# A change to a kernel

A Trainium2 kernel in Tile. Each change is traced through the code before it is run; then its result is given, and at the end why.

## The inputs

From the reference program:

~~~python
D_MODEL = 1024
BATCH = 1
SEQ = 512
DEPTH = 1
HEAD_DIM = 64
MIX_WIDTH = D_MODEL
NSA_WIDTH = MIX_WIDTH // 2
DSA_WIDTH = MIX_WIDTH - NSA_WIDTH
NSA_HEADS = NSA_WIDTH // HEAD_DIM
NSA_KV_HEADS = 2
NSA_KV_W = NSA_KV_HEADS * HEAD_DIM
DSA_HEADS = DSA_WIDTH // HEAD_DIM
DSA_KV_HEADS = 2
DSA_KV_W = DSA_KV_HEADS * HEAD_DIM
IDX_HEADS = 4
IDX_DIM = 64
CMP_BLOCK = 32
CMP_STRIDE = 16
CMP_HIDDEN = 256
SEL_BLOCK = 64
SEL_TOPN = 16
WINDOW = 512
DSA_TOPK_MAX = 256
ROPE_THETA = 10000.0
EPS = 1e-6
Q_BLOCK = 128
SEL_Q_BLOCK = 64
NEG = -1e30
FORCE = 1e6
ATTN_SCALE = HEAD_DIM ** -0.5
IN_WIDTHS = (NSA_WIDTH, NSA_KV_W, NSA_KV_W, NSA_KV_W, NSA_KV_W, NSA_KV_W, NSA_KV_W,
             3 * NSA_HEADS, NSA_WIDTH,
             DSA_WIDTH, DSA_KV_W, DSA_KV_W, IDX_HEADS * IDX_DIM, IDX_DIM, IDX_HEADS, DSA_WIDTH)
IN_COLS = sum(IN_WIDTHS)
kernel_name = "hymba_nsa_dsa_hybrid_layer"
_drawn_inputs = setup_inputs
def setup_inputs(seed: int = 0) -> dict:
    key = jax.random.key(seed)
    k = jax.random.split(key, 18)
    L = DEPTH
    Dh = HEAD_DIM
    def nrm(kk, shape, scale):
        return jax.random.normal(kk, shape, jnp.float32) * scale
    def gain(kk, n):
        return 1.0 + 0.01 * jax.random.normal(kk, (L, n), jnp.float32)
    return {
        "x": nrm(k[0], (BATCH, SEQ, D_MODEL), 1.0),
        "norm_gain": gain(k[1], D_MODEL),
        "w_in": nrm(k[2], (L, D_MODEL, IN_COLS), D_MODEL ** -0.5),
        "nsa_q_gain": gain(k[3], Dh),
        "nsa_kc_gain": gain(k[4], Dh),
        "nsa_ks_gain": gain(k[5], Dh),
        "nsa_kw_gain": gain(k[6], Dh),
        "cmp_pe_k": nrm(k[7], (L, CMP_BLOCK, Dh), 0.1),
        "cmp_k_w1": nrm(k[8], (L, CMP_BLOCK * Dh, CMP_HIDDEN), (CMP_BLOCK * Dh) ** -0.5),
        "cmp_k_b1": nrm(k[9], (L, CMP_HIDDEN), 0.01),
        "cmp_k_w2": nrm(k[10], (L, CMP_HIDDEN, Dh), CMP_HIDDEN ** -0.5),
        "cmp_pe_v": nrm(k[11], (L, CMP_BLOCK, Dh), 0.1),
        "cmp_v_w1": nrm(k[12], (L, CMP_BLOCK * Dh, CMP_HIDDEN), (CMP_BLOCK * Dh) ** -0.5),
        "cmp_v_b1": nrm(k[13], (L, CMP_HIDDEN), 0.01),
        "cmp_v_w2": nrm(k[14], (L, CMP_HIDDEN, Dh), CMP_HIDDEN ** -0.5),
        "dsa_q_gain": gain(k[15], Dh),
        "dsa_k_gain": gain(k[16], Dh),
        "w_out": nrm(k[17], (L, MIX_WIDTH, D_MODEL), MIX_WIDTH ** -0.5),
    }
def setup_inputs(seed=0):
    import zlib
    import numpy as np
    out = dict(_drawn_inputs(seed))
    spreads = {}
    factors = {'norm_gain': 8.0,
     'nsa_q_gain': 8.0,
     'nsa_kc_gain': 32.863,
     'nsa_ks_gain': 8.0,
     'nsa_kw_gain': 8.0,
     'cmp_pe_k': 8.0,
     'cmp_k_b1': 30.566,
     'cmp_pe_v': 12.589,
     'cmp_v_b1': 64.0,
     'dsa_q_gain': 8.0,
     'dsa_k_gain': 8.0}
    for name, (base, spread) in spreads.items():
        noise = np.random.default_rng([zlib.crc32(name.encode()), seed]).standard_normal(out[name].shape)
        drawn = base * np.exp(spread * noise) if base else spread * noise
        out[name] = __import__('jax').numpy.asarray(drawn.astype(out[name].dtype))
    for name, factor in factors.items():
        out[name] = (out[name] * factor).astype(out[name].dtype)
    return out
~~~

## The kernel

This version passes the check below. Parts that the changes do not touch are left out, as marked.

~~~python
# ... lines 1 to 5 stand in the diff
from concourse._compat import with_exitstack
F32 = mybir.dt.float32
F32R = mybir.dt.float32r
BF16 = mybir.dt.bfloat16
I32 = mybir.dt.int32
AF = mybir.ActivationFunctionType
ALU = mybir.AluOpType
AX = mybir.AxisListType
S, D, HD = 512, 1024, 64
NT = S // 128
KB = D // 128
NEG = -1e30
EPS = 1e-6
SCALE = HD ** -0.5
TOPK = 128
# ... lines 21 to 40 left out
for _n, _r in CHUNKS:
    WCOLS[_n] = sum(b - a for a, b in _r)
# ... lines 43 to 45 left out
WMAX = max(n for name, n in WCOLS.items() if name != "I")
OUT_ORDER = [0, 1, 2, 3, 4, 5, 6, 7]
C_ID = 0
C_COS = 128
C_SIN = C_COS + NT * HD
C_TRI = C_SIN + NT * HD
C_CMASK = C_TRI + 128
C_VALID = C_CMASK + NT * 32
C_CCOS = C_VALID + 2
C_CSIN = C_CCOS + HD
C_TOT = C_CSIN + HD
# ... lines 57 to 70 stand in the diff
    PSUM = bass.MemoryType.PSUM
    const = ctx.enter_context(tc.tile_pool(name="const", bufs=1))
    wp = ctx.enter_context(tc.tile_pool(name="wp", bufs=2))
# ... lines 74 to 92 stand in the diff
        return psum.tile([128, 512], F32, tag=tag, name=name, bufs=BANKS[tag])
    arenas = {}
    for dt, n, nm in ((F32, ARENA, "arena"), (F32R, ARENA_R, "arena_r")):
        arenas[dt] = [const.tile([128, n], dt, tag=nm, name=nm), 0]
    def carve(shape, dt):
        n = 1
        for d in shape:
            n *= d
# ... lines 101 to 109 left out
        return v.rearrange("p (" + " ".join(names) + ") -> p " + " ".join(names), **dict(zip(names[:-1], shape[:-1])))
# ... lines 111 to 113 left out
    for part in ("hi", "lo"):
        hT[part] = const.tile([128, KB, S], F32R, tag="hT" + part, name="hT" + part)
    def load_raw(src, shape, name, where=None):
        tag, bufs = where or ("raw", RAWB)
        v = wp.tile(shape, F32, tag=tag, name=name, bufs=bufs)
        nc.sync.dma_start(v, src)
        return v
    lo_turn = [0]
    def split(raw, hi, lo, engine=None):
        nc.scalar.copy(hi, raw)
        if engine is None:
            lo_turn[0] += 1
# ... lines 126 to 132 stand in the diff
        lo = wp.tile([128, KB, WMAX], F32R, tag="wlo", name="wlo_" + name)
        src = win[:, WOFF[name]:WOFF[name] + KB * n].rearrange("p (k c) -> p k c", k=KB)
# ... lines 135 to 147 stand in the diff
        for k in range(KB):
            for a, b in ((hT["hi"], hi), (hT["hi"], lo), (hT["lo"], hi)):
                nc.tensor.matmul(out_ps, a[:, k, tsl], b[:, k, :],
                                 start=(k == 0 and b is hi and a is hT["hi"]),
                                 stop=(k == KB - 1 and a is hT["lo"]))
            yield 3 * COST * out_ps.shape[-1]
    def projT(out_ps, w, c0):
        hi, lo = w
        csl = slice(c0, c0 + 128)
        for k in range(KB):
            for a, b in ((hT["hi"], hi), (hT["lo"], hi), (hT["hi"], lo)):
                nc.tensor.matmul(out_ps, b[:, k, csl], a[:, k, :],
                                 start=(k == 0 and b is hi and a is hT["hi"]),
                                 stop=(k == KB - 1 and b is lo))
            yield 3 * COST * S
    def rsqrt(y, a, n, p=128, tag="nw", magic=MAGIC):
        yi = work.tile([128, 16], I32, tag=tag + "i", name=tag + "i", bufs=2)[:p, :n]
        t = work.tile([128, 16], F32, tag=tag + "t", name=tag + "t", bufs=2)[:p, :n]
        ah = work.tile([128, 16], F32, tag=tag + "a", name=tag + "a", bufs=2)[:p, :n]
        nc.vector.tensor_scalar(yi, a.bitcast(I32), 1, None, op0=ALU.logical_shift_right)
        nc.vector.tensor_scalar(yi, yi, -1.0, magic, op0=ALU.mult, op1=ALU.add)
        nc.vector.tensor_scalar(ah, a, -0.5, None, op0=ALU.mult)
        cur = yi.bitcast(F32)
        for _ in range(3):
            nc.vector.tensor_tensor(t, cur, cur, op=ALU.mult)
            nc.vector.tensor_tensor(t, t, ah, op=ALU.mult)
            nc.vector.scalar_tensor_tensor(y, t, 1.5, cur, op0=ALU.add, op1=ALU.mult)
            cur = y
    tri = carve([S + 384], BF16)
    nc.gpsimd.memset(tri, 0.0)
    warm = ps("O", "warm")
    for _ in range(WARM):
        nc.tensor.matmul(warm, tri[:, :128], tri[:, :S], start=True, stop=True)
# ... lines 181 to 183 left out
    hi = wp.tile([128, KB, 352], F32R, tag="whiI", name="whi_I", bufs=1)[:, :, :nI]
    lo = wp.tile([128, KB, 352], F32R, tag="wloI", name="wlo_I", bufs=1)[:, :, :nI]
    src = win[:, WOFF["I"]:WOFF["I"] + KB * nI].rearrange("p (k c) -> p k c", k=KB)
    sqs = work.tile([128, 2, S], F32, tag="sqs", name="sqs", bufs=1)
    Ips = [ps("mm" if t < 2 else "S", f"I_{t}") for t in range(NT)]
    NI = [92 if t == 0 else nI for t in range(NT)]
    def squares(xraw, k0, k1):
        for k in range(k0, k1):
            r = xraw[:, k - k0, :]
            sq = sqs[:, k % 2, :]
            if k >= 2:
                sq = work.tile([128, S], F32, tag="sqx", name="sqx", bufs=2)
# ... lines 196 to 199 left out
            if k >= 2:
                (nc.gpsimd if k % 2 else nc.vector).tensor_tensor(sqs[:, k % 2, :], sqs[:, k % 2, :], sq, op=ALU.add)
    for k0, k1 in ((0, 1), (1, 2), (2, 4), (4, 6), (6, 8)):
        sl = slice(k0, k1)
        xraw = load_raw(xT[:, sl, :], [128, k1 - k0, S], f"xT{k0}", where=("four", 4))
        raw = load_raw(src[:, sl, :], [128, k1 - k0, nI], f"raw_I{k0}", where=("raw", RAWB))
        for k in range(k0, k1):
            r = xraw[:, k - k0, :]
            nc.scalar.activation(hT["hi"][:, k, :], r, AF.Copy, scale=ngt[:, k:k + 1])
            nc.vector.scalar_tensor_tensor(hT["lo"][:, k, :], r, ngt[:, k:k + 1],
                                           hT["hi"][:, k, :].bitcast(F32), op0=ALU.mult, op1=ALU.subtract)
            split(raw[:, k - k0, :], hi[:, k, :], lo[:, k, :], nc.gpsimd if k in (1, 3, 5) else nc.vector)
            for a, b in ((hT["hi"], hi), (hT["lo"], hi), (hT["hi"], lo)):
                for t in range(NT):
                    nc.tensor.matmul(Ips[t][:, :NI[t]], a[:, k, t * 128:(t + 1) * 128], b[:, k, :NI[t]],
                                     start=(k == 0 and b is hi and a is hT["hi"]), stop=(k == KB - 1 and b is lo))
# ... lines 216 to 221 left out
    def x_stats():
# ... lines 223 to 226 left out
        nc.vector.tensor_scalar(vx, ssx[:, :NT], 1.0 / D, EPS, op0=ALU.mult, op1=ALU.add)
# ... lines 228 to 231 left out
    cs = carve([C_TOT], F32)
    nc.sync.dma_start(cs, cst)
    ident = cs[:, C_ID:C_ID + 128]
    cosd = cs[:, C_COS:C_COS + NT * HD].rearrange("p (t d) -> p t d", t=NT)
    sind = cs[:, C_SIN:C_SIN + NT * HD].rearrange("p (t d) -> p t d", t=NT)
    nc.gpsimd.tensor_copy(tri[:, S - 128:S], cs[:, C_TRI:C_TRI + 128])
    cmask = cs[:, C_CMASK:C_CMASK + NT * 32].rearrange("p (t c) -> p t c", t=NT)
    valid = cs[:, C_VALID:C_VALID + 1]
# ... lines 240 to 246 stand in the diff
        gn = gain(j, name)
        c = work.tile([128, NT, HD], F32, tag="tabc", name="tabc_" + name, bufs=2)
        s = work.tile([128, NT, HD], F32, tag="tabs", name="tabs_" + name, bufs=2)
        nc.gpsimd.tensor_tensor(c, cosd, gn[:, :, :HD].to_broadcast([128, NT, HD]), op=ALU.mult)
        nc.gpsimd.tensor_tensor(s, sind, gn[:, :, HD:].to_broadcast([128, NT, HD]), op=ALU.mult)
        return c, s
    def swap(ap):
        return ap.rearrange("p h (a d) -> p h a d", a=2)[:, :, ::-1, :]
    def rope(dst, src_ps, nh, ct, st, p=128, add=None, tag="rt", wide=4):
        t1 = work.tile([128, wide, HD], F32, tag=tag + "1", name=tag + "1", bufs=RTB if tag == "rt" else 1)[:p, :nh, :]
        t2 = work.tile([128, wide, HD], F32, tag=tag + "2", name=tag + "2", bufs=RTB if tag == "rt" else 1)[:p, :nh, :]
        v = src_ps.rearrange("p (h d) -> p h d", h=nh)
        nc.vector.tensor_tensor(t1, v, ct, op=ALU.mult)
        nc.vector.tensor_tensor(t2.rearrange("p h (a d) -> p h a d", a=2), swap(v),
                                st.rearrange("p h (a d) -> p h a d", a=2), op=ALU.mult)
        (add or nc.gpsimd).tensor_tensor(dst, t1, t2, op=ALU.add)
    def sumsq(ss, src_ps, nh):
        for h in range(nh):
            sq = work.tile([128, HD], F32, tag="sq", name="sq", bufs=1)
# ... lines 266 to 271 left out
    def norm_scale(R, ss, nh):
        a = work.tile([128, NT, 4], F32, tag="na", name="na", bufs=2)[:, :, :nh]
        y = work.tile([128, 16], F32, tag="ny", name="ny", bufs=2)[:, :NT * nh]
        af = work.tile([128, 16], F32, tag="naf", name="naf", bufs=2)[:, :NT * nh]
        af3 = af.rearrange("p (t h) -> p t h", t=NT)
        nc.vector.tensor_scalar(a, ss, 1.0 / HD, None, op0=ALU.mult)
        nc.vector.tensor_tensor(af3, a, epsv[:, :, None].to_broadcast([128, NT, nh]), op=ALU.add)
        rsqrt(y, af, NT * nh)
        y3 = y.rearrange("p (t h) -> p t h", t=NT)
        for t in reversed(range(NT)):
            nc.gpsimd.tensor_tensor(R[:, t], R[:, t], y3[:, t, :, None].to_broadcast([128, nh, HD]), op=ALU.mult)
    def norm_of(y, ss, nh):
        af = work.tile([128, 16], F32, tag="naf", name="naf", bufs=2)
        nc.vector.tensor_tensor(af.rearrange("p (t h) -> p t h", t=NT), ss, epsh[:, :, None].to_broadcast([128, NT, nh]),
                                op=ALU.add)
        rsqrt(y.rearrange("p t h -> p (t h)"), af, NT * nh, magic=MAGIC - 2.0 ** 31)
    def kstack(dst, R, h0, nh, back=False):
# ... lines 289 to 292 left out
        for g in range(nh):
            src_ = p[g * HD:(g + 1) * HD, :]
            nc.scalar.copy(dst[g][0:64], src_)
            nc.vector.tensor_tensor(dst[g][64:128], src_, dst[g][0:64].bitcast(F32), op=ALU.subtract)
    qbufs = []
    for i in range(2):
        qb = carve([2, 4, 128], F32R)
        nc.gpsimd.memset(qb[64:128, 1].bitcast(F32), 0.0)
        qbufs.append(qb)
    qcount = [0]
    def qstack(R, t):
        p = ps("S", "qT_ps")
# ... lines 305 to 310 left out
        for o in range(2):
            src_ = pv[o * 64:(o + 1) * 64]
            nc.scalar.copy(qv[0:64, 0, :, o, :], src_)
            nc.vector.tensor_tensor(qv[0:64, 1, :, o, :], src_, qv[0:64, 0, :, o, :].bitcast(F32), op=ALU.subtract)
            nc.scalar.copy(qv[64:128, 0, :, o, :], src_)
        return q
    ridx = b8.tile([128, NT, 5, HD], F32, tag="ridx", name="ridx")
    rest = work.tile([128, NT, 28], F32, tag="rest", name="rest", bufs=1)
    for t in (0, 1, 2, 3):
        p = Ips[t]
        rope(ridx[:, t, 4:5], p[:, :64], 1, cosd[:, t:t + 1, :], sind[:, t:t + 1, :], add=nc.vector)
        nc.scalar.copy(rest[:, t], p[:, 64:92])
        if t:
# ... lines 324 to 330 stand in the diff
    if True:
        rb = rstd[:, :, None]
        nc.gpsimd.tensor_tensor(ridx[:, :, 4], ridx[:, :, 4], rb.to_broadcast([128, NT, HD]), op=ALU.mult)
        nc.vector.tensor_tensor(wi, rest[:, :, :4], rb.to_broadcast([128, NT, 4]), op=ALU.mult)
        nc.vector.scalar_tensor_tensor(wi, wi, 0.5, rb.to_broadcast([128, NT, 4]), op0=ALU.mult, op1=ALU.mult)
        nc.gpsimd.tensor_tensor(rest[:, :, 4:], rest[:, :, 4:], rb.to_broadcast([128, NT, 24]), op=ALU.mult)
        for t in range(NT):
            nc.scalar.activation(gate[:, t], rest[:, t, 4:].rearrange("p (g r b) -> p g b r", g=2, b=3), AF.Tanh, scale=0.5)
        nc.vector.tensor_scalar(gate, gate, 0.25, 0.25, op0=ALU.mult, op1=ALU.add)
    kdi = b8.tile([128, 3, S], F32R, tag="kdi", name="kdi")
    mbias = {0: tri[:, S - 128:S]}
    scores = b8.tile([128, 1152], F32, tag="scores", name="scores")
    masks = b8.tile([128, 1152], BF16, tag="masks", name="masks")
    def indexer():
        kstack([kdi[:, 2, :]], ridx, 4, 1)
        yield 0.4
        nq = qstack(ridx, 3)
        yield 0.2 + PAUSE
        for i in (3, 2, 1):
            n = 128 * (i + 1)
            q, nq = nq, qstack(ridx, i - 1) if i > 1 else None
            yield 0.2
            s0 = 64 * i * (i + 1) - 128
            sc = scores[:, s0:s0 + n]
            for h in range(4):
                p = ps("S", f"idx{i}{h}")
                nc.tensor.matmul(p[:, :n], q[:, 0, h, :], kdi[:, 2, :n], start=True, stop=False)
                nc.tensor.matmul(p[:, :n], q[:, 1, h, :], kdi[:, 2, :n], start=False, stop=True)
                rl = work.tile([128, S], F32, tag="rl", name=f"rl{i}{h}", bufs=2)[:, :n]
                nc.scalar.activation(rl, p[:, :n], AF.Relu, scale=SCALE)
                if h == 0:
                    nc.vector.tensor_scalar(sc, rl, wi[:, i, 0:1], None, op0=ALU.mult)
# ... lines 363 to 383 stand in the diff
    nc.sync.dma_start(b1r, b1.rearrange("(o a) b -> o a b", o=1).partition_broadcast(64))
    w2t = carve([2, 2, HD], F32)
    nc.sync.dma_start(w2t, w2)
    gkc = gain(5, "kc")
    vall = carve([NT * 4 + 2, 2, HD], F32R)
    vsw = vall[:, :NT * 4].rearrange("p (t b) s d -> p t b s d", t=NT)
    vcs = vall[:, NT * 4:]
    kn = [b8.tile([128, 2 * S + 32], F32R, tag=f"kn{g}", name=f"kn{g}") for g in range(2)]
    K_CMP, K_SEL = S, S + 32
    diag = carve([4, 128], BF16)
    nc.gpsimd.memset(diag, 0.0)
    for h in range(4):
        nc.gpsimd.memset(diag[32 * h:32 * h + 32, h], 1.0)
    w1t = {}
    FSs = {}
    def load_w1(kv):
# ... lines 400 to 415 stand in the diff
            rr = rrow.rearrange("p (m a) -> p a m", a=2)
            for g in range(2):
                for a in range(2):
                    nc.vector.tensor_tensor(kt2[64 * a:64 * a + 64, g, :], pp[64 * g:64 * g + 64, a, :],
                                            rr[64 * a:64 * a + 64, a, :], op=ALU.mult)
            FF = b8.tile([128, 16, 2, 32], F32, tag="FF", name="FF")
            FS = b8.tile([128, 16, 2, 64], F32R, tag=f"FS{kv}", name=f"FS{kv}")
            nc.gpsimd.memset(FF[:, :, :, NCMP:], 0.0)
            for g in range(2):
                for half in range(2):
                    js = slice(8 * half, 8 * half + 8)
                    src_ = kt2[:, g, 8 * half:8 * half + 8 * NCMP].rearrange("p (c j) -> p j c", j=8)
                    nc.gpsimd.tensor_tensor(FF[:, js, g, :NCMP], src_,
# ... lines 429 to 435 stand in the diff
        scr = work.tile([64, 2, 256], F32, tag="t2k", name="scr", bufs=2)
        u, th = scr[:, 0], scr[:, 1]
        hid = ps("O", f"hid{kv}")
        for jj in range(16):
            f = FS[:, jj].rearrange("p a c -> p (a c)")
            for x in range(2):
                nc.tensor.matmul(hid[:, :256], f, w1t[kv, jj // 2][x][:, jj % 2],
                                 start=(jj == 0 and x == 0), stop=(jj == 15 and x == 1))
            if jj % 2:
                yield 0.43
        nc.scalar.copy(th, hid[64:128, :256])
        nc.vector.tensor_tensor(u, hid[:64, :256], b1r[:, kv], op=ALU.add)
        nc.vector.tensor_tensor(u, u, th, op=ALU.add)
        nc.scalar.activation(th, u, AF.Tanh, scale=0.5)
        nc.vector.scalar_tensor_tensor(u, th, 1.0, u, op0=ALU.add, op1=ALU.mult)
        FSs[kv] = (hid, u)
    def hidden1(kv):
        hid, u = FSs[kv]
# ... lines 454 to 456 left out
        rep = 4 if kv else 1
        uT = work.tile([128, 512], F32, tag="uT", name="uT", bufs=1)[:, :128 * rep]
# ... lines 459 to 461 left out
        FSs[kv] = (hid, uT)
        yield 0.2
    def hidden2(kv):
        hid, uT = FSs[kv]
        if kv:
            for g in range(2):
                for half in range(2):
                    nc.tensor.matmul(hid[:, 384 + 64 * g:448 + 64 * g], uT[:, half, g].rearrange("p r c -> p (r c)"),
                                     w2t[:, kv, half], start=(half == 0), stop=(half == 1))
        else:
            c2 = hid[:64, 384:448]
            for half in range(2):
                nc.tensor.matmul(c2, uT[:, half].rearrange("p g r c -> p (g r c)"), w2t[:, kv, half],
                                 start=(half == 0), stop=(half == 1))
        yield 0.4
        if kv == 0:
            kscr = work.tile([128, 512], F32, tag="t2k", name="kscr", bufs=2)[:64]
# ... lines 479 to 481 left out
            ss = work.tile([64, 1], F32, tag="kss", name="kss", bufs=1)
            y = work.tile([64, 1], F32, tag="ky", name="ky", bufs=1)
            nc.scalar.activation(sq, kc, AF.Square, accum_out=ss)
            nc.vector.tensor_scalar(ss, ss, 1.0 / HD, EPS, op0=ALU.mult, op1=ALU.add)
            rsqrt(y, ss, 1, p=64, tag="nk")
            cg = kscr[:, 128:256].rearrange("p (a b) -> p a b", a=2)
            nc.gpsimd.tensor_tensor(cg[:, 0], ccos, gkc[:64, 0, :HD], op=ALU.mult)
            nc.gpsimd.tensor_tensor(cg[:, 1], csin, gkc[:64, 0, HD:], op=ALU.mult)
            kr = kscr[:, 256:320].rearrange("p (a b) -> p a b", a=1)
            rope(kr, kc, 1, cg[:, 0:1], cg[:, 1:2], p=64, tag="rk", wide=1)
# ... lines 492 to 494 left out
        else:
            for g in range(2):
                c2 = hid[:, 384 + 64 * g:448 + 64 * g]
                nc.scalar.activation(vcs[:, g, 0], c2, AF.Copy, scale=0.5)
                nc.vector.scalar_tensor_tensor(vcs[:, g, 1], c2, 0.5, vcs[:, g, 0].bitcast(F32),
                                               op0=ALU.mult, op1=ALU.subtract)
    def hidden3():
        kp = ps("S", "kc_ps")[:64, :64]
        nc.tensor.transpose(kp, FSs["kr"], ident[:64, :64])
        for g in range(2):
# ... lines 505 to 507 left out
            nc.vector.tensor_tensor(dst[64:128], src_, dst[0:64].bitcast(F32), op=ALU.subtract)
        yield 0.1
# ... lines 510 to 512 left out
        rope(R[:, t], p, nh, tab[0][:, t:t + 1, :].to_broadcast([128, nh, HD]),
             tab[1][:, t:t + 1, :].to_broadcast([128, nh, HD]))
    def values_of(p, t, dst):
        src_ = p.rearrange("p (c d) -> p c d", d=HD)
        nc.scalar.activation(dst[:, :, 0, :], src_, AF.Copy, scale=rstd[:, t:t + 1])
        nc.vector.scalar_tensor_tensor(dst[:, :, 1, :], src_, rstd[:, t:t + 1], dst[:, :, 0, :].bitcast(F32),
                                       op0=ALU.mult, op1=ALU.subtract)
    def chunk(name, evac, done=None, first=None, after=()):
        if first:
# ... lines 522 to 531 stand in the diff
            if t in after:
                yield from after[t]
    def sums(name):
        return work.tile([128, NT, 4], F32, tag="ss", name="ss_" + name, bufs=3)
    def b1_first():
        queue_chunk("B2")
        load_w1(0)
        ST["kb_raw"] = [work.tile([128, NT, 2, HD], F32, tag="m2", name=f"kb_raw{b}", bufs=2) for b in range(2)]
        ST["ss_kb"] = [sums(f"kb{b}")[:, :, :2] for b in range(2)]
# ... lines 541 to 547 left out
    def kb_stack():
        for b in range(2):
            kstack([k[:, 0:S] if b else k[:, K_SEL:] for k in kn], ST["kb_raw"][b], 0, 2, back=bool(b))
            yield 0.4
    vd = carve([NT, 2, 2, HD], F32R)
    def e_first():
        ST["kd_raw"] = work.tile([128, NT, 2, HD], F32, tag="m2", name="kd_raw", bufs=2)
# ... lines 555 to 559 left out
    def kd_stack():
        kstack([kdi[:, 0, :], kdi[:, 1, :]], ST["kd_raw"], 0, 2)
        yield 0.4
    Rs = {}
    rs = {(key, g): carve([NT, 4], F32) for key in "qd" for g in range(2)}
    def queries(name, key, j, g, nxt, after=()):
        def first():
            if nxt:
                queue_chunk(nxt)
            if g == 0:
                ST["tab" + key] = tables(j, key)
            Rs[key, g] = b8.tile([128, NT, 4, HD], F32, tag=f"R_{key}{g}", name=f"R_{key}{g}")
            ST["ss" + name] = sums(name)
        return chunk(name, lambda p, t: heads_of(p, ST["ss" + name], t, Rs[key, g], 4, ST["tab" + key]),
                     lambda: norm_of(rs[key, g], ST["ss" + name], 4), first, after)
    zs = []
    def zchunk(j, nxt):
        if nxt:
            queue_chunk(nxt)
        if j % 2 == 0:
            zs.append(b8.tile([128, 4, S], F32, tag=f"z{j // 2}", name=f"z{j // 2}"))
# ... lines 581 to 596 stand in the diff
        n = src_.shape[-1]
        if h == 0:
            tag, bufs = ("pc", AHEAD + 1) if n == 32 else ("P0", 4) if u.name[:2] == "n0" else ("P", AHEAD + 1)
            u.P = work.tile([128, 4, n], F32, tag=tag, name="P_" + u.name, bufs=bufs)
            u.m = work.tile([128, 4], F32, tag="m", name="m", bufs=8)
            u.l = work.tile([128, 4], F32, tag="l", name="l", bufs=8)
        P, m, l = u.P, u.m, u.l
        nc.vector.tensor_tensor_reduce(P[:, h], src_, mask, u.r[:, h:h + 1], 3e38, op0=ALU.add, op1=ALU.min,
                                       accum_out=m[:, h:h + 1])
        nc.scalar.activation(P[:, h], P[:, h], AF.Exp, bias=m[:, h:h + 1], scale=-1.0, accum_out=l[:, h:h + 1])
        if h == 3:
            nc.vector.reciprocal(l, l)
            if u.gate is not None:
                nc.vector.tensor_tensor(l, l, u.gate, op=ALU.mult)
            if u.valid is not None:
# ... lines 612 to 620 left out
    def softmax_steps(k, parts):
        u = parts[0][0]
        n = k.shape[-1]
        for h in range(4):
            p = ps("S", "s_" + u.name)[:, :n]
            scores_of(p, u.q[0], h, k)
            for v, cols, mask in parts:
                softmax_of(v, h, p[:, cols], mask)
            yield 2 * COST * n
    def compressed_steps(u, k, mask):
        p = ps("S", "sc_" + u.name)
        for h in range(4):
            scores_of(p[:, 32 * h:32 * h + 32], u.q[0], h, k)
        for h in range(4):
            softmax_of(u, h, p[:, 32 * h:32 * h + 32], mask)
        yield 0.86
    def transposed(u, j, parts):
        p = ps("T", "T_" + u.name)
        ph = work.tile([128, 512], F32R, tag="pth", name="pth", bufs=TBUFS)
        pl = work.tile([128, 512], F32R, tag="ptl", name="ptl", bufs=TBUFS)
        if u.b == 2:
            nc.tensor.transpose(p[:, :128], u.P.rearrange("p h c -> p (h c)"), ident)
            pd = work.tile([128, 4, 128], F32, tag="t2k", name="pd", bufs=2)
# ... lines 644 to 646 left out
            nc.gpsimd.tensor_tensor(pl, pd, ph.bitcast(F32), op=ALU.subtract)
        else:
# ... lines 649 to 651 left out
            nc.vector.tensor_tensor(pl, p, ph.bitcast(F32), op=ALU.subtract)
        parts.append((u, j, ph, pl))
    def times_values(u, j, *parts):
# ... lines 655 to 657 left out
        end = u.last and j == len(u.v) - 1
        for x, pp in enumerate(parts):
            nc.tensor.matmul(o, u.v[j], pp, start=(u.first and j == 0 and x == 0), stop=(end and x == 1))
        if end:
            if u.dst is None:
                u.dst = work.tile([128, 2, 128], F32, tag="od", name="od_" + u.name, bufs=2)
# ... lines 664 to 666 left out
        return end
    def pv_steps(u, parts):
        for j in range(len(u.v) if u else LAG):
            if u:
                transposed(u, j, parts)
                yield 0.43
            if len(parts) > LAG or not u:
                blk = parts.pop(0)
                end = times_values(*blk)
                yield 0.43
                if end:
                    yield blk[0]
    def combine(o, dst):
        tmp = work.tile([128, 2, 128], F32, tag="ot", name="ot", bufs=2)
# ... lines 681 to 684 left out
        nc.gpsimd.tensor_tensor(dst, dst, tmp, op=ALU.add)
    on = b8.tile([128, NT, 2, 2, 128], F32, tag="on", name="on")
    od = {}
    def units_of(kind, i, g, done):
# ... lines 689 to 691 left out
        order = (1, 2, 0) if kind == "n" else (0,)
        for b in order:
# ... lines 694 to 698 left out
            u.first = b == order[0]
            u.last = b == order[-1]
            u.kind = kind
            u.r = rs["q" if kind == "n" else "d", g][:, i]
            u.newq = (kind, i, g) if u.first else None
            u.gate = gate[:, i, g, b, :] if kind == "n" else None
            u.valid = valid if u.b and i == 0 else None
            u.S = lambda: ()
            res.append(u)
# ... lines 708 to 714 stand in the diff
        uw.v = [pair(vsw[:, i - j, 2 + g]) for j in range(i + 1)]
        uc.v = [pair(vcs[:, g])]
        k, w0 = kn[g], S - n
        sel = lambda c: (us, slice(c, c + n), tri[:, S - n:S])
        win_ = (uw, slice(0, n), tri[:, S - 128:S - 128 + n])
        cmp = lambda c: (uc, slice(c, c + 32), cmask[:, i, :])
        if i == 0:
            us.S = lambda: softmax_steps(k[:, w0:K_SEL + n], [sel(n + 32), win_, cmp(n)])
        else:
            uw.S = lambda: softmax_steps(k[:, w0:S], [win_])
            if i < 3:
                us.S = lambda: softmax_steps(k[:, K_CMP:K_SEL + n], [sel(32), cmp(0)])
            else:
                us.S = lambda: softmax_steps(k[:, K_SEL:], [sel(0)])
                uc.S = lambda: compressed_steps(uc, k[:, K_CMP:K_SEL], cmask[:, i, :])
        return res
    def q_steps(u):
        if u.newq:
            kind, i, g = u.newq
            u.q[0] = qstack(Rs["q" if kind == "n" else "d", g], i)
            yield 0.2
    def interleave(a, b, na, nb):
        x = y = 0
        a, b = iter(a), iter(b)
        while True:
            if b is not None and (a is None or y * na <= x * nb):
# ... lines 741 to 743 left out
            if it is None:
                return
            try:
                yield next(it)
                if it is a:
# ... lines 749 to 751 left out
            except StopIteration:
                if it is a:
# ... lines 754 to 756 left out
                if a is None and b is None:
                    return
    def attention(units):
# ... lines 760 to 762 left out
        for k, u in enumerate(units):
            ahead.setdefault(max(k - (2 if u.kind == "n" else 1), 0), []).append(u)
        for k in range(-AHEAD, len(units) + 1):
            s = [q_steps(u) for u in ahead.get(k + AHEAD, ())]
            u, v = at(k), at(k + AHEAD)
            if v:
                s.append(v.S())
            pv = pv_steps(u, parts) if k >= 0 else ()
            yield from interleave(pv, itertools.chain(*s), 2 * len(u.v) if u else 1, 5)
    wo = {}
    mxs = {}
    def load_wout(ks):
        def piece(k, hi, lo):
            for c in range(2):
                csl = slice(c * 512, c * 512 + 512)
                raw = load_raw(wout[:, k:k + 1, csl], [128, 1, 512], f"wor{k}{c}")
                if c < WDVE:
                    nc.vector.tensor_copy(hi[:, csl], raw[:, 0, :])
                    nc.gpsimd.tensor_tensor(lo[:, csl], raw[:, 0, :], hi[:, csl].bitcast(F32), op=ALU.subtract)
                else:
                    split(raw[:, 0, :], hi[:, csl], lo[:, csl], nc.vector if c else nc.gpsimd)
            wo[k] = (hi, lo)
        if ks[0] < 4:
            hi = wp.tile([128, 2, D], F32R, tag="whi", name=f"wohi{ks[0]}")
            lo = wp.tile([128, 2, D], F32R, tag="wlo", name=f"wolo{ks[0]}")
        else:
            hi = const.tile([128, 4, D], F32R, tag="hThi", name="wohi")
            lo = const.tile([128, 4, D], F32R, tag="hTlo", name="wolo")
        for x, k in enumerate(ks):
            piece(k, hi[:, x], lo[:, x])
    def mix(half, i, g):
# ... lines 794 to 801 left out
        nc.vector.tensor_tensor(m[:, 1], o, m[:, 0].bitcast(F32), op=ALU.subtract)
        for k in range(2):
            mxs[i, 4 * half + 2 * g + k] = (m[:, 0, k], m[:, 1, k])
    outs = {}
    def out_half(i, half):
        isl = slice(i * 128, (i + 1) * 128)
        if half == 0:
            outs[i] = [ps("mm", f"out{i}{c}") for c in range(2)]
            outs[i, "x"] = [load_raw(x[isl, c * 512:c * 512 + 512], [128, 512], f"xres{i}{c}", where=("t2k", 2))
                            for c in range(2)]
        for c in range(2):
            csl = slice(c * 512, (c + 1) * 512)
            p = outs[i][c]
            for k in range(4 * half, 4 * half + 4):
                hi, lo = wo[k]
                mx = mxs[i, k]
                for a, b in ((mx[0], hi), (mx[0], lo), (mx[1], hi)):
                    nc.tensor.matmul(p, a, b[:, csl], start=(k == 0 and b is hi and a is mx[0]),
                                     stop=(k == 7 and a is mx[1]))
                yield 3 * COST * 512
            if half:
                xr = outs[i, "x"][c]
                nc.vector.tensor_tensor(xr, p, xr, op=ALU.add)
                nc.sync.dma_start(out[isl, csl], xr)
    def weave(att, until, fill, ratio, extra=0.0, lead=0.0):
        att = iter(att)
        jobs = itertools.chain.from_iterable(fill)
        def run(credit):
            while credit > 0:
# ... lines 831 to 837 stand in the diff
        for c in att:
            if isinstance(c, Unit):
# ... lines 840 to 846 stand in the diff
        def g():
            f(*a)
            return
            yield
        return g()
    nothing = lambda: None
    weave((), None, [chunk_C(0)], 1.0)
# ... lines 854 to 860 stand in the diff
        hidden(0),
        kb_stack(),
        call(load_w1, 1),
        queries("Q1", "q", 0, 0, "Q2", {0: hidden1(0), 1: hidden2(0)}),
        hidden(1),
    ], 1.0)
    units = []
    for g in range(2):
# ... lines 869 to 888 left out
        call(load_wout, [2, 3]),
        call(load_wout, [4, 5, 6, 7]),
    ], RA, X2)
    for g in range(2):
        mix(0, 3, g)
    weave(att, "d310", [out_half(3, 0)], 0.0, X3)
    for i in (2, 1, 0):
        for g in range(2):
# ... lines 897 to 902 stand in the diff
        return np.ascontiguousarray(a.reshape(a.shape[0] // 128, 128, -1).transpose(1, 0, 2))
    x = np.asarray(inp["x"])[0]
    w_in = np.asarray(inp["w_in"])[0]
    chunks = []
    for _, r in CHUNKS:
        chunks.append(tile_k(np.concatenate([w_in[:, a:b] for a, b in r], axis=1)).reshape(128, -1))
    w_out = np.asarray(inp["w_out"])[0]
    names = ["nsa_q_gain", "nsa_ks_gain", "nsa_kw_gain", "dsa_q_gain", "dsa_k_gain", "nsa_kc_gain"]
    gains = []
    for n in names:
        g = np.asarray(inp[n])[0]
        gains.append(np.concatenate([g, g[32:], g[:32]]))
# ... lines 915 to 917 left out
    w2 = [tile_k(np.asarray(inp[n])[0]) for n in ("cmp_k_w2", "cmp_v_w2")]
    return {
# ... lines 920 to 927 left out
        "w2": np.ascontiguousarray(np.stack(w2, axis=1)),
# ... lines 929 to 931 left out
def _constants():
    import numpy as np
    half = HD // 2
    inv = (np.float32(10000.0) ** (-np.arange(half, dtype=np.float32) / np.float32(half))).astype(np.float32)
    def tab(pos):
        ang = pos.astype(np.float32)[:, None] * inv[None, :]
        c, s = np.cos(ang), np.sin(ang)
        return np.concatenate([c, c], 1), np.concatenate([-s, s], 1)
    c = np.zeros((128, C_TOT), np.float32)
# ... lines 941 to 945 left out
    c[:, C_TRI:C_TRI + 128] = np.where(q[None, :] <= q[:, None], 0.0, NEG)
# ... lines 947 to 949 left out
    c[:, C_CMASK:C_CMASK + NT * 32] = np.where(ok, 0.0, NEG).reshape(NT, 128, 32).transpose(1, 0, 2).reshape(128, -1)
# ... lines 951 to 956 left out
_INS = ["xT", "x", "ng", "win", "gains", "peT", "w1", "b1", "w2", "wout", "cst"]
def kernel(**inputs):
    import concourse.bacc as _bacc
    import concourse.tile as _tile
    from concourse.bass_utils import run_bass_kernel_spmd as _run
# ... lines 962 to 964 left out
    for name in _INS:
        a = lay[name]
        arrays[f"in_{name}_dram"] = a
        args.append(nc.dram_tensor(f"in_{name}_dram", a.shape, mybir.dt.from_np(a.dtype), kind="ExternalInput").ap())
# ... lines 969 to 973 left out
~~~

## The check

Each version is built for the chip and then run in the instruction-level simulator with its race detector on. The run must end, and the outputs must be finite and agree with the reference within bounds. A version can fail by a data race, a semaphore race, a deadlock, NaN or inf, wrong values, a read of memory that it has not written, or a refusal by the build. The simulator fills memory that was never written with NaN and refuses most reads of bytes that still belong to an earlier tile. Tile gives a tile its slot at its first write; tiles of one tag take their slots in the order in which the code first writes them, while other ready work may be reordered; a deadlock over slots is found when the kernel is built.

## Change 1, to the kernel above

~~~diff
--- before.py
+++ after.py
@@ -1,5 +1,6 @@
 import itertools
-from contextlib import ExitStack, nullcontext
+from collections import defaultdict
+from contextlib import ExitStack
 import concourse.bass as bass
 import concourse.tile as tile
 from concourse import mybir
@@ -57,14 +58,143 @@
 ARENA = 2760
 ARENA_R = 5376
 WARM = 9
-TOPK_PACE = 3.0
 RTB = 4
 COST = 1 / 2400
 TBUFS, AHEAD, LAG = 3, 3, 2
 WDVE, WMOD = 1, 5
+R0, X0, L0 = 1.0, 0.5, 2.0
+W1MOD, FSP, ZPOOL = 5, 0, 0
 RA, X1, X2, X3, X4 = 0.2, 0.32, 0.4, 0.5, 0.2
 PAUSE, LEAD, RAWB, W1B = 2.0, 5.0, 6, 8
 MAGIC = float(0x5F3759DF)
+LATENCY = {
+    ("PE", "DVE"): 197, ("PE", "Activation"): 198, ("PE", "Pool"): 200,
+    ("DVE", "PE"): 205, ("DVE", "DVE"): 127, ("DVE", "Activation"): 128, ("DVE", "Pool"): 156,
+    ("Activation", "PE"): 262, ("Activation", "DVE"): 35, ("Activation", "Activation"): 260, ("Activation", "Pool"): 160,
+    ("Pool", "PE"): 145, ("Pool", "DVE"): 75, ("Pool", "Activation"): 80, ("Pool", "Pool"): 97,
+    ("SP", "PE"): 900, ("SP", "DVE"): 950, ("SP", "Activation"): 900, ("SP", "Pool"): 950,
+}
+URGENT, SOON = 300, 600
+def set_order(tc):
+    insts = [i for i in tc.nc.cur_bb.bb.instructions if hasattr(i, "outs") and len(list(i.outs))]
+    count = len(insts)
+    eng = [str(i.engine).split(".")[-1] for i in insts]
+    before = [set() for _ in insts]
+    def aps(i):
+        return [(w, ap) for w, l in ((False, i.ins), (True, i.outs)) for ap in l if hasattr(ap, "bass_ap")]
+    def free(ap):
+        n = 1
+        for _, d in list(ap.ap)[1:]:
+            n *= d
+        return n
+    def cost(i, e):
+        acc = aps(i)
+        n = max(free(ap) for _, ap in acc)
+        ins = [ap for w, ap in acc if not w]
+        bank = any(bass.MemoryType.PSUM in str(ap.bass_ap.tensor.space) for ap in ins if hasattr(ap.bass_ap.tensor, "space"))
+        if e == "SP":
+            return 450, 128 * n * 4 / 360
+        if e == "PE":
+            wide = len(ins) > 1 and str(ins[0].dtype).endswith("float32") and not i.is_transpose
+            return max(107, n * (4 if wide else 1) / 2.4), 0
+        if e == "Activation":
+            return (50 if bank else 93) + 0.834 * n + 93 * (len(ins) - 1) + 93 * (len(list(i.outs)) - 1), 0
+        small = sum(free(ap) == 1 for ap in ins)
+        if e == "DVE":
+            return 69 + 61 * small + (0.521 if len(ins) - small < 2 and not bank else 1.041) * n, 0
+        return 161 + 83 * small + (0.834 if len(ins) - small < 2 else 2.06) * n, 0
+    seen, used, ring = {}, {}, {}
+    last_pe = None
+    for k, i in enumerate(insts):
+        acc = []
+        for w, ap in aps(i):
+            t = ap.bass_ap.tensor
+            dims = list(ap.ap)
+            row, size = dims[0][0], 2 if str(ap.dtype).endswith("16") else 4
+            p0, off = divmod(ap.bass_ap.offset, row) if row else (0, ap.bass_ap.offset)
+            end = off + sum((n - 1) * abs(st) for st, n in dims[1:]) + 1
+            acc.append((t.name, bass.MemoryType.PSUM in str(getattr(t, "space", "")), w, p0, p0 + dims[0][1], off * size, end * size))
+            if getattr(t, "tag", None):
+                u = used.setdefault(t.name, [])
+                if not u:
+                    ring.setdefault(t.tag, (t.tag_meta.bufs, []))[1].append(t.name)
+                if not u or u[-1] != k:
+                    u.append(k)
+        for name, bank, w, p0, p1, a, b in acc:
+            for j, w2, q0, q1, c, d in seen.get(name, ()):
+                if a < d and c < b and (bank or (w or w2) and p0 < q1 and q0 < p1):
+                    before[k].add(j)
+        for name, bank, w, p0, p1, a, b in acc:
+            l = seen.setdefault(name, [])
+            if w and not bank:
+                l[:] = [x for x in l if x[0] == k or not (p0 <= x[2] and x[3] <= p1 and a <= x[4] and x[5] <= b)]
+            l.append((k, w, p0, p1, a, b))
+        if eng[k] == "PE":
+            if last_pe is not None:
+                before[k].add(last_pe)
+            last_pe = k
+    for bufs, names in ring.values():
+        names.sort(key=lambda name: int(name.rsplit("_", 1)[1]))
+        for x, name in enumerate(names):
+            u = used[name]
+            for k in u[1:]:
+                before[k].add(u[0])
+            if x:
+                before[u[0]].add(used[names[x - 1]][0])
+            if x >= bufs:
+                for k in u:
+                    before[k].update(used[names[x - bufs]])
+    after = [[] for _ in insts]
+    for k in range(count):
+        before[k].discard(k)
+        for j in before[k]:
+            after[j].append(k)
+    costs = [cost(i, e) for i, e in zip(insts, eng)]
+    def gap(j, k):
+        return 0 if eng[j] == eng[k] == "PE" else LATENCY.get((eng[j], eng[k]), 120)
+    left = [len(b) for b in before]
+    topo = [k for k in range(count) if not left[k]]
+    for k in topo:
+        for q in after[k]:
+            left[q] -= 1
+            if not left[q]:
+                topo.append(q)
+    assert len(topo) == count
+    latest = [0.0] * count
+    for k in reversed(topo):
+        latest[k] = min((latest[q] - gap(k, q) for q in after[k]), default=0.0) - sum(costs[k])
+    left = [len(b) for b in before]
+    ready = [0.0] * count
+    idle = defaultdict(float)
+    waiting = defaultdict(list)
+    for k in range(count):
+        if not left[k]:
+            waiting[eng[k]].append(k)
+    order = defaultdict(list)
+    for _ in range(count):
+        now, e = min((max(idle[e], min(ready[k] for k in l)), e) for e, l in waiting.items() if l)
+        l = waiting[e]
+        k = min((k for k in l if ready[k] <= now), key=lambda k: latest[k])
+        u = min((q for q in l if now < ready[q] < now + min(SOON, costs[k][0])), key=lambda q: latest[q], default=None)
+        if u is not None and latest[u] + URGENT < latest[k]:
+            k = min((q for q in l if ready[q] <= now and now + costs[q][0] <= ready[u] + 50),
+                    key=lambda q: latest[q], default=u)
+        l.remove(k)
+        end = max(idle[e], ready[k]) + costs[k][0]
+        idle[e] = end
+        if e == "SP":
+            end = max(end + 650, idle["transfers"]) + costs[k][1]
+            idle["transfers"] = end
+        order[e].append(k)
+        for q in after[k]:
+            left[q] -= 1
+            ready[q] = max(ready[q], end + gap(k, q))
+            if not left[q]:
+                waiting[eng[q]].append(q)
+    for e in ("DVE", "Activation", "Pool", "SP"):
+        for j, k in zip(order[e], order[e][1:]):
+            tc.add_manual_dep(insts[k], insts[j].name, mybir.DependencyInfo(
+                mybir.DependencyClass.NoSync, mybir.DependencyReason.DATA), reason="set_order")
 @with_exitstack
 def tile_hybrid_layer(ctx, tc, xT, x, ng, win, gains, peT, w1, b1, w2, wout, cst, out):
     nc = tc.nc
@@ -74,19 +204,6 @@
     b8 = ctx.enter_context(tc.tile_pool(name="b8", bufs=1))
     work = ctx.enter_context(tc.tile_pool(name="work", bufs=2))
     psum = ctx.enter_context(tc.tile_pool(name="psum", bufs=2, space=PSUM))
-    def behind(engine):
-        ins = next((i for i in reversed(nc.cur_bb.bb.instructions) if i.engine == engine), None)
-        return tc.issue_after(ins) if ins is not None else nullcontext()
-    spare = []
-    clock = [0.0, 0.0]
-    def spend(c):
-        clock[0] += c
-        while spare and clock[1] < clock[0]:
-            with behind(mybir.EngineType.DVE):
-                if next(spare[0], None) is None:
-                    spare.pop(0)
-            clock[1] += TOPK_PACE
-        clock[1] = max(clock[0], clock[1])
     ctx.enter_context(tc.manual_schedule(engines={mybir.EngineType.PE}))
     BANKS = {"mm": 2, "S": 2, "T": 2, "O": 2}
     def ps(tag, name):
@@ -126,7 +243,6 @@
             engine = nc.vector if lo_turn[0] % WMOD == 0 else nc.gpsimd
         engine.tensor_tensor(lo, raw, hi.bitcast(F32), op=ALU.subtract)
     W = {}
-    pieces = []
     def queue_chunk(name):
         n = WCOLS[name]
         hi = wp.tile([128, KB, WMAX], F32R, tag="whi", name="whi_" + name)
@@ -135,13 +251,8 @@
         for i in range(4):
             sl = slice(2 * i, 2 * i + 2)
             raw = load_raw(src[:, sl, :], [128, 2, n], f"raw_{name}{i}")
-            pieces.append((raw, hi[:, sl, :n], lo[:, sl, :n]))
+            split(raw, hi[:, sl, :n], lo[:, sl, :n])
         W[name] = (hi[:, :, :n], lo[:, :, :n])
-    def next_piece(n=1, paced=True):
-        for _ in range(n):
-            if pieces:
-                with behind(mybir.EngineType.Activation) if paced else nullcontext():
-                    split(*pieces.pop(0))
     def proj(out_ps, w, t):
         hi, lo = w
         tsl = slice(t * 128, (t + 1) * 128)
@@ -240,7 +351,7 @@
     ccos = cs[:64, C_CCOS:C_CCOS + HD]
     csin = cs[:64, C_CSIN:C_CSIN + HD]
     def gain(j, name):
-        gn = work.tile([128, 1, 2 * HD], F32, tag="gn", name="gn_" + name, bufs=2)
+        gn = work.tile([128, 1, 2 * HD], F32, tag="gkc" if j == 5 else "gn", name="gn_" + name, bufs=2)
         nc.sync.dma_start(gn, gains[j:j + 1, :].partition_broadcast(128))
         return gn
     def tables(j, name):
@@ -324,7 +435,6 @@
             rope(ridx[:, t, :4], p[:, 92:348], 4, cosd[:, t:t + 1, :].to_broadcast([128, 4, HD]),
                  sind[:, t:t + 1, :].to_broadcast([128, 4, HD]), add=nc.vector)
     queue_chunk("C")
-    next_piece(4, False)
     queue_chunk("B1")
     wi = carve([NT, 4], F32)
     gate = carve([NT, 2, 3, 4], F32)
@@ -363,21 +473,13 @@
                 else:
                     nc.vector.scalar_tensor_tensor(sc, rl, wi[:, i, h:h + 1], sc, op0=ALU.mult, op1=ALU.add)
                 yield 2 * COST * n
-            spare.append(largest(i, sc, masks[:, s0:s0 + n]))
-    def bias_of(i):
-        while i not in mbias:
-            if next(spare[0], None) is None:
-                spare.pop(0)
-        return mbias[i]
-    def largest(i, sc, mask):
-        nc.vector.tensor_tensor(sc[:, -128:], sc[:, -128:], tri[:, S - 128:S], op=ALU.add)
-        m8 = work.tile([128, 8], F32, tag="m8", name="m8", bufs=1)
-        for _ in range(TOPK // 8):
-            nc.vector.max(m8, sc)
-            nc.vector.match_replace(sc, m8, sc, -3e38)
-            yield 1
-        nc.vector.tensor_scalar(mask, sc, -2e38, NEG, op0=ALU.is_gt, op1=ALU.mult)
-        mbias[i] = mask
+            nc.vector.tensor_tensor(sc[:, n - 128:], sc[:, n - 128:], tri[:, S - 128:S], op=ALU.add)
+            m8 = work.tile([128, 8], F32, tag="m8", name="m8", bufs=1)
+            for _ in range(TOPK // 8):
+                nc.vector.max(m8, sc)
+                nc.vector.match_replace(sc, m8, sc, -3e38)
+            mbias[i] = masks[:, s0:s0 + n]
+            nc.vector.tensor_scalar(mbias[i], sc, -2e38, NEG, op0=ALU.is_gt, op1=ALU.mult)
     pet = carve([2, 16], F32)
     nc.sync.dma_start(pet, peT)
     b1r = work.tile([64, 2, 256], F32, tag="b1r", name="b1r", bufs=1)
@@ -400,16 +502,13 @@
         for j in range(8):
             raw = load_raw(w1[:, kv, 2 * j:2 * j + 2, :], [128, 2, 256], f"raw_w1{kv}{j}")
             w1t[kv, j] = [wp.tile([128, 2, 256], F32R, tag=f"w1{x}", name=f"w1{x}{kv}{j}", bufs=W1B) for x in "hl"]
-            pieces.append((raw, *w1t[kv, j]))
+            split(raw, *w1t[kv, j], nc.vector if j % W1MOD == 0 else nc.gpsimd)
     def chunk_C(kv):
         if True:
             p = ps("mm", f"C_{kv}")
-            next_piece()
             for k, c in enumerate(projT(p, W["C"], 128 * kv)):
                 if kv == 0 and k == 6:
                     row_stats()
-                if k == 4:
-                    next_piece()
                 yield c
             kt2 = work.tile([128, 2, S // 2], F32, tag="t2k", name="kt2", bufs=2)
             pp = p.rearrange("p (m a) -> p a m", a=2)
@@ -429,7 +528,7 @@
                                             pet[:, kv, js, None].to_broadcast([128, 8, NCMP]), op=ALU.add)
             f = FF.rearrange("p j g c -> p j (g c)")
             nc.scalar.copy(FS[:, :, 0], f)
-            nc.vector.tensor_tensor(FS[:, :, 1], f, FS[:, :, 0].bitcast(F32), op=ALU.subtract)
+            (nc.gpsimd if FSP else nc.vector).tensor_tensor(FS[:, :, 1], f, FS[:, :, 0].bitcast(F32), op=ALU.subtract)
             FSs[kv] = FS
     def hidden(kv):
         FS = FSs[kv]
@@ -522,10 +621,7 @@
             first()
         for t in range(NT):
             p = ps("mm", f"{name}_{t}")
-            for k, c in enumerate(proj(p[:, :256], W[name], t)):
-                if k % 4 == 0:
-                    next_piece(-(-len(pieces) // (2 * NT - 2 * t - k // 4)))
-                yield c
+            yield from proj(p[:, :256], W[name], t)
             evac(p[:, :256], t)
             if t == NT - 1 and done:
                 done()
@@ -581,16 +677,12 @@
         z = zs[j // 2]
         for c in range(2):
             p = ps("mm", f"z{j}{c}")
-            next_piece()
-            for k, cost in enumerate(projT(p, W[f"Z{j}"], 128 * c)):
-                if k == 4:
-                    next_piece()
-                yield cost
+            yield from projT(p, W[f"Z{j}"], 128 * c)
             zc = z[:, 2 * (j % 2) + c, :]
             nc.vector.tensor_tensor(zc, p, rrow, op=ALU.mult)
             th = work.tile([128, S], F32, tag="t2k", name="zth", bufs=2)
             nc.scalar.activation(th, zc, AF.Tanh, scale=0.5)
-            nc.vector.scalar_tensor_tensor(zc, th, 1.0, zc, op0=ALU.add, op1=ALU.mult)
+            (nc.gpsimd if ZPOOL else nc.vector).scalar_tensor_tensor(zc, th, 1.0, zc, op0=ALU.add, op1=ALU.mult)
     class Unit:
         pass
     def softmax_of(u, h, src_, mask):
@@ -708,7 +800,7 @@
         pair = lambda v: v.rearrange("p a d -> p (a d)")
         if kind == "d":
             u.v = [pair(vd[:, j, g]) for j in range(i + 1)]
-            u.S = lambda: softmax_steps(kdi[:, g, :max(n, 256)], [(u, slice(0, n), bias_of(i))])
+            u.S = lambda: softmax_steps(kdi[:, g, :max(n, 256)], [(u, slice(0, n), mbias[i])])
             return res
         us, uw, uc = res
         us.v = [pair(vsw[:, j, g]) for j in range(i + 1)]
@@ -831,7 +923,6 @@
                 f = next(jobs, None)
                 if f is None:
                     break
-                spend(f)
                 credit -= f
             return credit
         credit = run(lead)
@@ -840,7 +931,6 @@
                 if c.name == until:
                     break
                 continue
-            spend(c)
             credit = run(credit + c * ratio + extra)
         run(1e9)
     def call(f, *a):
@@ -854,7 +944,7 @@
     weave(indexer(), None, [
         chunk_C(1),
         chunk("B1", b1_evac, b1_done, b1_first),
-    ], 1.0, 0.5, 2.0)
+    ], R0, X0, L0)
     weave((), None, [
         call(queue_chunk, "Q1"),
         chunk("B2", lambda p, t: values_of(p, t, vsw[:, t])),
@@ -897,6 +987,7 @@
             mix(0, i, g)
         weave(att, f"d{i}10", [out_half(i + 1, 1), out_half(i, 0)], RA, X4)
     weave((), None, [out_half(0, 1)], 1.0)
+    set_order(tc)
 def _layouts(inp):
     import numpy as np
     def tile_k(a):
~~~

### Trace

**Step 1. The diff, hunk by hunk.**
- Imports: `nullcontext` goes and `defaultdict` arrives.
- Constants: `TOPK_PACE` goes; `R0, X0, L0` and `W1MOD, FSP, ZPOOL` arrive.
- `set_order`: it builds a dependence graph, list-schedules it, and adds NoSync edges along DVE, Activation, Pool and SP.
- `behind`, `spare`, `clock` and `spend` are removed.
- `pieces` and `next_piece` are removed. `queue_chunk` and `load_w1` call `split` at once (tags `raw`, `whi`, `wlo`, `w1h`, `w1l`).
- `gain`: j == 5 takes tag `gkc`, bufs 2.
- `indexer`: the top-k is inlined, `bias_of` goes, and `mbias[i]` is set there.
- `chunk_C`, `chunk`, `zchunk`: pacing is removed. `weave`: `spend` is removed. `set_order(tc)` is the last call.

**Step 2. Leftover names.** Do any removed names survive? The printed uses of `next_piece`, `spend`, `behind`, `bias_of`, `spare` and `TOPK_PACE` are all on minus lines. `FSP` and `ZPOOL` are 0, so both expressions pick `nc.vector`, as before. Some lines are left out and cannot be read, but the diff does not touch them.

**Step 3. Immediate splits against slots.** `whi` has two slots. C and B1 are queued first and fill them. B2 is queued in `b1_first`, and the chain `chunk_C(1), chunk("B1", ...)` finishes every matmul that reads C before `first()` runs, so C's readers are traced ahead of B2's first write. Q1 is queued in the next `weave`, after `run(1e9)` has drained all B1 matmuls. Q2 is queued by Q1's `first`, after the B2 chunk. No PE instruction that a slot waits for is traced behind one needing that slot.

`raw` has six slots, and in `queue_chunk` and `load_w1` each is read by the `split` right after its load. `w1h` and `w1l` have eight slots each and eight tiles per kv. `call(load_w1, 1)` follows `hidden(0)`, whose 32 matmuls release them. Each split now precedes the matmuls reading it, so no operand is read unwritten.

**Step 4. Top-k.** For i=3, n=512 and s0=640, so the slice is 640:1152. For i=2, n=384 and s0=256. For i=1, n=256 and s0=0. These are disjoint and fill 1152. `sc[:, n - 128:]` equals the old `sc[:, -128:]`. Sixteen rounds of eight still pick 128. `m8` is a single buffer used serially on DVE, with every access a tile dependence.

Could a DSA unit ask for `mbias[i]` before it exists? The code after the final `yield` for i=1 runs when `weave` exhausts `indexer()`, since `until` is None there. The units are built later, and `mbias[0]` is preset.

**Step 5. The `gkc` tag.** One tile of 2*64 fp32 is 512 B, and two slots take 1 KiB per partition. Growth is small and the total cannot be formed from the printed lines. `gkc` is loaded by `gain(5, "kc")` and read in `hidden2(0)`. It now holds no `gn` slot meanwhile, so `tables` has two free slots.

**Step 6. Can the new edges form a cycle among themselves?** Data edges go from an earlier `j` to a later `k`. Ring edges sort by the number in the name and say: first write before other uses, previous first write before this one, and all uses of tile x-bufs before this tile. `assert len(topo) == count` rejects a cycle in that graph. The list schedule only appends an instruction once `left` is 0, so the chains follow one topological order. If every real dependence is in or implied by the graph, the added edges cannot close a cycle.

**Step 7. Is the slot rule strong enough?** Tile x needs x-bufs+1 earlier tiles freed. The chain of first writes gives x-1 before x, and x-1 already waits for x-1-bufs. By induction tiles 0 to x-bufs are all done. Whichever slot Tile grants, the graph covers it. Creation order against first-write order: `kb_raw` and `out{i}{c}` are created in pairs and used in index order as far as printed; `whi`, `raw`, `w1h` and `P` are written immediately. The `kb` evacuation is left out.

**Step 8. Interval bookkeeping.** `swap` reverses a dimension, so its offset is the high half. For one head at column 0, off=32 and end=32+32+31+1=96. The true range is 0:64, so the modelled read is shifted. Does an edge vanish? The printed PSUM sources were written over whole ranges covering both halves, so the producer edge remains, and reuse edges come from `used`, not intervals. The surplus 64:96 only adds a forward edge. Pruning on a strided cover is safe: the covering write already depends on what it prunes, and a later overlap meets that write.

**Step 9. PSUM disjoint columns.** The test needs `a < d and c < b` even for a bank. Tile serializes same-bank pairs of two engines, so disjoint-column reads may have real edges that the model lacks. Ips is the sharpest case: DVE reads :64 and 92:348, ACT reads 64:92. Real order for tile t would be DVE a_t, ACT c_t, DVE b_t. Ring order on `rt1` fixes a0,a1,b1,a2,b2,a3,b3. A cycle needs ACT to place c2 before c1: c2, c1, b1, a2, c2.

The priorities oppose it. The PE stream has C_0 first, and lead 2.0 places several 0.64 steps of C_1 ahead of `kstack`. C_0 and C_1 take the `mm` banks of Ips 0 and 1, whereas S serves Ips 2 and 3. The `rest` ring makes c0 first, after which c1 is more urgent than c2 and becomes ready no later. ACT order 0,1,2,3 results.

**Step 10. The other shared banks.** In `compressed_steps` all four matmul groups precede the DVE reads on PE; a bank edge from group 3 to the first read needs nothing beyond the q already used by an earlier unit and the k that group 0 reads too. For `hid`, ACT reads 64:128 and DVE :64 of the same columns; the `bank` term ignores partitions, so that pair is in the graph. Value evacuations per `g` alternate ACT and DVE with data edges between them. B1's evacuation is left out, so some risk stays.

**Step 11. Races and values.** Added edges are NoSync and only choose an order; Tile's own waits are untouched. Arithmetic is unchanged: some subtractions move between DVE and Pool, both on SBUF, which Pool may access.

**Step 12. Weighing.** The one live danger is a deadlock at build through a bank dependence that the graph omits. The riskiest new constraint is the Ips read order, closed by C_1 being traced ahead of `kstack` through `L0` and by the `rt` ring. The rest is covered by the topological construction with its `left[q]` count. The forecast is a pass.

Verdict before the run: it passes the check (chance of passing: 74 in 100).

### Result

The version deadlocked.

~~~text
DeadlockException: cap-gate deadlock; caps={arena_const_56: 1, arena_r_const_56: 1, hThi_const_56: 1, hTlo_const_56: 1, O_psum_68: 2, whiI_wp_59: 1, wloI_wp_59: 1, sqs_work_65: 1, mm_psum_68: 2, S_psum_68: 2, four_wp_59: 4, raw_wp_59: 28, sqx_work_65: 2, nwi_work_65: 2, nwt_work_65: 2, nwa_work_65: 2, ridx_b8_62: 1, rest_work_65: 1, rt1_work_65: 4, rt2_work_65: 4, whi_wp_59: 2, wlo_wp_59: 2, kdi_b8_62: 1, scores_b8_62: 1, masks_b8_62: 1, b1r_work_65: 1, gkc_work_65: 2, kn0_b8_62: 1, kn1_b8_62: 1, on_b8_62: 1, T_psum_68: 3, t2k_work_65: 2, FF_b8_62: 1, FS0_b8_62: 1, FS1_b8_62: 1, w1h_wp_59: 8, w1l_wp_59: 8, m2_work_65: 2, ss_work_65: 3, gn_work_65: 2, tabc_work_65: 2, tabs_work_65: 2, rl_work_65: 2, sq_work_65: 1, m8_work_65: 1, na_work_65: 2, ny_work_65: 2, naf_work_65: 2, R_q0_b8_62: 1, uT_work_65: 1, kss_work_65: 1, ky_work_65: 1, nki_work_65: 2, nkt_work_65: 2, nka_work_65: 2, rk1_wor
  line 1061, in kernel: with _tile.TileContext(nc, schedule_with_timeline_sim=True, auto_bufs=True) as tc:
~~~

## Why change 1 failed

Another version passed the same check. Against the failing version:

~~~diff
--- before.py
+++ after.py
@@ -122,7 +122,7 @@
                     u.append(k)
         for name, bank, w, p0, p1, a, b in acc:
             for j, w2, q0, q1, c, d in seen.get(name, ()):
-                if a < d and c < b and (bank or (w or w2) and p0 < q1 and q0 < p1):
+                if (a <= d and c <= b) if bank else (w or w2) and a < d and c < b and p0 < q1 and q0 < p1:
                     before[k].add(j)
         for name, bank, w, p0, p1, a, b in acc:
             l = seen.setdefault(name, [])
~~~

`set_order` fixes a total order per engine on DVE, Activation, Pool and SP. That is sure to be safe only if its graph holds or implies every dependence Tile draws; otherwise a chain can run against one. For PSUM it tests `a < d and c < b`, so ranges that merely touch get no edge, though Tile tracks dependences by bank.

Such pairs stand in the code. In `Ips[t]` for t from 1 to 3 (tile 0 has no third read), `p[:, :64]` is bytes 0 to 256, `p[:, 64:92]` is 256 to 368, and `p[:, 92:348]` is 368 to 1392. DVE, Activation and DVE read them in turn. The copy into `rest` and the first read of `p[:, 92:348]` therefore get no edge. If the Activation chain puts that copy behind work that needs a DVE instruction chained after that read, the orders close a ring. `vcs` reads of columns 384:448 and 448:512 in `hidden2` touch in the same way.

Which pair closed the ring is not named; the `Ips` reads are only likely. `assert len(topo) == count` tests the incomplete graph and cannot see this. The message reports a `cap-gate deadlock` during the build. The repair's `a <= d and c <= b` adds the edges for touching ranges, which cures this ordering. Apart columns of one bank still get none; that they are harmless is shown only by this pass. The rule comes from the code and the repair, not the message.

On a chip. The build stops while the instructions are being ordered, so no program exists and nothing reaches a chip.

The trace in hindsight. Step 9 reached the right place and closed it wrongly. It saw that the model may lack real bank edges, then tried a single ring, "c2, c1, b1, a2, c2", and ended with "ACT order 0,1,2,3 results". That order was assumed from urgency, never computed. Even if true it closes nothing: the copy of one tile can still sit behind other Activation work that depends on DVE work chained after `p[:, 92:348]`. The `rest` copies feed `wi` and `gate`, and they also hold the `Ips` banks that later tiles take; whether they got a late place is not shown.

Step 6 stated the condition, "If every real dependence is in or implied by the graph", and step 12 leaned on it after step 9 had put it in doubt. Step 10 passed over the touching `vcs` reads, where the DVE read of one `g` precedes the Activation read of the next.

Step 3's "`raw` has six slots" does not match the message, which prints `raw_wp_59: 28`, and `T_psum_68: 3` against `"T": 2`; `auto_bufs=True` stands in the blamed line. The repair does not touch this.

To carry over. When a kernel adds per-engine order edges from its own dependence graph, compare its PSUM overlap test with Tile's bank-level tracking, touching column ranges included. A missing edge is closed by adding it or by a path through other edges, not by a guess at priorities.
